# A change to a kernel

A Trainium2 kernel in Tile for eight cores. Each change is traced through the code before it is run; then its result is given, and at the end why.

## The inputs

From the reference program:

~~~python
D_MODEL = 1024
BATCH = 1
SEQ = 256
DEPTH = 2
D_MIX = D_MODEL
D_ATTN = D_MIX // 2
D_POOL = D_MIX - D_ATTN
N_HEADS = 8
HEAD_DIM = D_ATTN // N_HEADS
ROT_DIM = HEAD_DIM // 4
ROPE_THETA = 500000.0
MOBA_BLOCK = 256
MOBA_TOPK = 3
Q_CHUNK = 32
POOL_WINDOWS = (2, 4, 8, 16)
N_POOL_GROUPS = len(POOL_WINDOWS)
POOL_GROUP = D_POOL // N_POOL_GROUPS
D_IN = 3 * D_ATTN + D_POOL
N_EXPERTS = 16
N_EXPERT_GROUPS = 4
EXPERTS_PER_GROUP = N_EXPERTS // N_EXPERT_GROUPS
TOP_K = 2
D_EXPERT = 512
DEEPNORM_ALPHA = (2 * DEPTH) ** 0.25
DEEPNORM_BETA = (8 * DEPTH) ** -0.25
N_MOD = 6
LN_EPS = 1e-5
NEG_INF = -1e30
kernel_name = "hymba_moba_pool_grouped_moe_deepnorm"
_drawn_inputs = setup_float32
def setup_float32(seed: int = 0) -> dict:
    key = jax.random.key(0)
    ks = jax.random.split(key, 20)
    f32 = jnp.float32
    nrm = lambda k, shape, s: jax.random.normal(k, shape, f32) * s
    x = jax.random.normal(ks[0], (BATCH, SEQ, D_MODEL), f32)
    c = jax.random.normal(ks[1], (BATCH, D_MODEL), f32)
    w_mod = nrm(ks[2], (DEPTH, D_MODEL, N_MOD * D_MODEL), 0.5 * D_MODEL ** -0.5)
    b_mod = nrm(ks[3], (DEPTH, N_MOD * D_MODEL), 0.02)
    w_in = nrm(ks[4], (DEPTH, D_MODEL, D_IN), D_MODEL ** -0.5)
    col_scale = jnp.concatenate([jnp.ones((2 * D_ATTN,), f32),
                                 jnp.full((D_ATTN,), DEEPNORM_BETA, f32),
                                 jnp.ones((D_POOL,), f32)])
    w_in = w_in * col_scale
    w_pool = nrm(ks[5], (DEPTH, N_POOL_GROUPS, POOL_GROUP, POOL_GROUP), POOL_GROUP ** -0.5 * DEEPNORM_BETA)
    pool_scale = 1.0 + nrm(ks[6], (DEPTH, D_POOL), 0.1)
    w_out = nrm(ks[7], (DEPTH, D_MIX, D_MODEL), D_MIX ** -0.5 * DEEPNORM_BETA)
    ln1_g = 1.0 + nrm(ks[8], (DEPTH, D_MODEL), 0.05)
    ln1_b = nrm(ks[9], (DEPTH, D_MODEL), 0.02)
    w_router = nrm(ks[10], (D_MODEL, N_EXPERTS), D_MODEL ** -0.5)
    router_bias = nrm(ks[11], (N_EXPERTS,), 0.01)
    w_gate = nrm(ks[12], (DEPTH, N_EXPERTS, D_MODEL, D_EXPERT), D_MODEL ** -0.5)
    w_up = nrm(ks[13], (DEPTH, N_EXPERTS, D_MODEL, D_EXPERT), D_MODEL ** -0.5)
    w_down = nrm(ks[14], (DEPTH, N_EXPERTS, D_EXPERT, D_MODEL), D_EXPERT ** -0.5 * DEEPNORM_BETA)
    ln2_g = 1.0 + nrm(ks[15], (DEPTH, D_MODEL), 0.05)
    ln2_b = nrm(ks[16], (DEPTH, D_MODEL), 0.02)
    return {"x": x, "c": c, "w_mod": w_mod, "b_mod": b_mod, "w_in": w_in,
            "w_pool": w_pool, "pool_scale": pool_scale, "w_out": w_out,
            "ln1_g": ln1_g, "ln1_b": ln1_b, "w_router": w_router,
            "router_bias": router_bias, "w_gate": w_gate, "w_up": w_up,
            "w_down": w_down, "ln2_g": ln2_g, "ln2_b": ln2_b}
def setup_float32(seed=0):
    import zlib
    import numpy as np
    out = dict(_drawn_inputs(seed))
    spreads = {}
    factors = {'b_mod': 3.182, 'pool_scale': 6.646}
    for name, (base, spread) in spreads.items():
        noise = np.random.default_rng([zlib.crc32(name.encode()), seed]).standard_normal(out[name].shape)
        drawn = base * np.exp(spread * noise) if base else spread * noise
        out[name] = __import__('jax').numpy.asarray(drawn.astype(out[name].dtype))
    for name, factor in factors.items():
        out[name] = (out[name] * factor).astype(out[name].dtype)
    return out
def setup_inputs():
    return {k: jnp.asarray(v).astype(jnp.bfloat16) for k, v in setup_float32(0).items()}
~~~

## The kernel

This version passes the check below. Parts that the changes do not touch are left out, as marked.

~~~python
import numpy as np
import ml_dtypes
import concourse.bass as bass
from concourse import mybir
BF = mybir.dt.bfloat16
F32 = mybir.dt.float32
I32 = mybir.dt.int32
ALU = mybir.AluOpType
AF = mybir.ActivationFunctionType
AX = mybir.AxisListType
MESH = ("core_a", "core_b", "hbm")
GROUPS = [list(range(8))]
DEPTH = 2
ALPHA = float((2 * DEPTH) ** 0.25)
EPS = 1e-5
CAP = 64
WINDOW = 4
OVER = (mybir.EngineType.PE, mybir.EngineType.DVE, mybir.EngineType.Activation)
def input_shard_spec():
    return {
        "x": (None, MESH, None),
        "w_pool": (None, ("core_a", "core_b"), None, "hbm"),
        "pool_scale": (None, MESH),
        "w_gate": (None, MESH, None, None),
        "w_up": (None, MESH, None, None),
        "w_down": (None, MESH, None, None),
    }
def _tables():
# ... lines 29 to 31 left out
    ident = np.eye(128, dtype=np.float32)
# ... lines 33 to 40 left out
    sel = np.zeros((128, 2, 32), np.float32)
# ... lines 42 to 56 left out
    cb = np.concatenate([ident, strict, ones, mask, perm, sel.reshape(128, 64)], axis=1).astype(bf)
    cc = np.concatenate([cos, sin], axis=1).astype(bf)
    tok = p % 32
    blk = (tok[:, None] == tok[None, :]).astype(np.float32) / 1024.0
    iot = np.broadcast_to(np.arange(CAP, dtype=np.float32)[None, :] - 1000.0, (128, CAP))
    slot = (p % CAP).astype(np.float32)[:, None]
    cf = np.concatenate([blk, iot, slot], axis=1).astype(np.float32)
    band = np.zeros((4, 128, 2, 256), np.float32)
    for g, w in enumerate((2, 4, 8, 16)):
        m = np.zeros((256, 256), np.float64)
        for tt in range(256):
            lo = max(0, tt - w + 1)
# ... lines 69 to 72 left out
def kernel(tc, ins, outs):
    nc = tc.nc
    out = outs[0]
    V, S, T, G, SY = nc.vector, nc.scalar, nc.tensor, nc.gpsimd, nc.sync
# ... lines 77 to 79 left out
    cf_d = nc.inline_tensor(cf_np, name="tab_f")
    band_d = nc.inline_tensor(band_np, name="tab_band")
    pid = SY.partition_id()
    NOSYNC = mybir.DependencyInfo(mybir.DependencyClass.NoSync, mybir.DependencyReason.DATA)
    SYNC = mybir.DependencyInfo(mybir.DependencyClass.Sync, mybir.DependencyReason.DATA)
    with (
        tc.sbuf_pool(name="wts", bufs=1) as wp,
        tc.sbuf_pool(name="act", bufs=1) as ap_,
        tc.psum_pool(name="ps", bufs=8) as pp,
    ):
        BIG = {"xg", "hT0", "hr", "yo", "yr", "hg", "fo"}
        def sb(shape, dt, name):
            if name in BIG:
                return ap_.tile(shape, dt, name=name, tag="big", bufs=3)
            tag = name
            for suf in ("_0", "_1"):
                tag = tag.removesuffix(suf)
            if tag in ("h1", "h2", "xf", "xn"):
                tag = "hx"
            return ap_.tile(shape, dt, name=name, tag=tag)
        ncoll = [0]
        def coll(o):
            ncoll[0] += 1
            return tc.collective(replica_groups=GROUPS, shared_outs=[o[:]], sems=1, stream=f"x{ncoll[0]}")
        def ps(shape, dt=F32):
            return pp.tile(shape, dt, tag="ps", name="ps")
        bulk = []
        gate = []
        order = []
        def load(o, i, big=True):
            d = SY.dma_start(out=o, in_=i)
            if order:
                tc.add_manual_dep(d.ins, order[-1].ins.name, NOSYNC, reason="order")
            order.append(d)
            if gate:
                tc.add_manual_dep(d.ins, gate.pop().ins.name, SYNC, reason="gate")
            if big:
                if len(bulk) >= WINDOW:
                    tc.add_manual_dep(d.ins, bulk[-WINDOW].ins.name, SYNC, reason="pace")
                bulk.append(d)
            return d
        W = {}
        def load_modA(l, parts=2):
            wm = wp.tile([128, 8, 256], BF, name="wmA")
            n = 8 // parts
            for h in range(parts):
                load(wm[:, n * h:n * h + n], ins["w_mod"][l, 128 * n * h:128 * n * h + 128 * n, bass.ds(pid * 256, 256)].rearrange("(k p) f -> p k f", p=128))
            W["modA", l] = wm
        def load_modB(l):
            wm = wp.tile([128, 8, 512], BF, name="wmB")
            for h in range(4):
                load(wm[:, 2 * h:2 * h + 2], ins["w_mod"][l, 256 * h:256 * h + 256, bass.ds(pid * 512 + 2048, 512)].rearrange("(k p) f -> p k f", p=128))
            W["modB", l] = wm
        def load_in(l):
            wi = wp.tile([128, 8, 320], BF, name=f"wi{l}")
            src = ins["w_in"][l].rearrange("(k p) f -> p k f", p=128)
            for n, off in enumerate((0, 512, 1024)):
                load(wi[:, :, 64 * n:64 * n + 64], src[:, :, bass.ds(pid * 64 + off, 64)])
            load(wi[:, :, 192:320], src[:, :, bass.ds((pid // 2) * 128 + 1536, 128)])
            W["in", l] = wi
        def load_small(l):
            wpl = wp.tile([128, 64], BF, name=f"wpl{l}")
            load(wpl[:], ins["w_pool"][l, 0], False)
            psc = wp.tile([128, 1], BF, name=f"psc{l}")
            load(psc[64:128, :], ins["pool_scale"][l].rearrange("(p o) -> p o", o=1), False)
            W["pool", l] = wpl
            pscf = wp.tile([128, 1], F32, name=f"pscf{l}")
            G.tensor_copy(pscf[64:128, :], psc[64:128, :])
            W["psc", l] = pscf
        def load_ln(l):
            for nm in ("ln1_g", "ln1_b", "ln2_g", "ln2_b"):
                tl = wp.tile([128, 256], BF, name=f"{nm}{l}")
                load(tl[:], ins[nm][l].rearrange("(j o c) -> j o c", j=4, o=1).broadcast_to([4, 32, 256]), False)
                W[nm, l] = tl
        def load_out(l):
            wo = wp.tile([128, 8, 1024], BF, name=f"wo{l}")
            src = ins["w_out"][l]
            for r in range(0, 8, 2):
                load(wo[0:64, r:r + 2], src[64 * r:64 * r + 128].rearrange("(r p) d -> p r d", p=64))
                load(wo[64:128, r:r + 2], src[512 + 64 * r:512 + 64 * r + 128].rearrange("(r p) d -> p r d", p=64))
            W["out", l] = wo
        def moe_pieces(l):
            ld = []
            for key, nm in (("g", "w_gate"), ("u", "w_up"), ("d", "w_down")):
                for e in range(2):
                    t = wp.tile([128, 4, 1024] if key == "d" else [128, 8, 512], BF, name=f"w{key}{l}{e}")
                    W[key, l, e] = t
                    for h in range(4):
                        if key == "d":
                            ld.append((t[:, h:h + 1], ins[nm][l, e, 128 * h:128 * h + 128].rearrange("(k p) f -> p k f", p=128)))
                        else:
                            ld.append((t[:, 2 * h:2 * h + 2], ins[nm][l, e, 256 * h:256 * h + 256].rearrange("(k p) f -> p k f", p=128)))
            return ld
        xo = wp.tile([128, 256], BF, name="xo")
        S.dma_start(out=xo[:], in_=ins["x"][0].rearrange("t (j c) -> j t c", j=4))
        cf = wp.tile([128, cf_np.shape[1]], F32, name="cf")
        c_sb = wp.tile([8, 128], BF, name="c_sb")
        S.dma_start(out=c_sb[:], in_=ins["c"][0].rearrange("(k p) -> k p", p=128))
        cb = wp.tile([128, cb_np.shape[1]], BF, name="cb")
        S.dma_start(out=cb[:], in_=cb_d[:, :])
        S.dma_start(out=cf[:], in_=cf_d[:, :])
        load_modA(0)
        bmA = wp.tile([4, 128], BF, name="bmA")
        bmB = wp.tile([8, 128], BF, name="bmB")
        load(bmA[0:2, :], ins["b_mod"][0, bass.ds(pid * 256, 256)].rearrange("(i p) -> i p", p=128), False)
        load(bmA[2:4, :], ins["b_mod"][1, bass.ds(pid * 256, 256)].rearrange("(i p) -> i p", p=128), False)
        load_in(0)
        cc_ = wp.tile([128, cc_np.shape[1]], BF, name="cc_")
        load(cc_[:], cc_d[:, :], False)
        band = wp.tile([128, 2, 256], BF, name="band")
# ... lines 190 to 196 left out
        wr = wp.tile([128, 8, 16], BF, name="wr")
        load(wr[:], ins["w_router"].rearrange("(k p) e -> p k e", p=128), False)
        rb = wp.tile([32, 16], BF, name="rb")
# ... lines 200 to 204 left out
        ident = cb[:, 0:128]
# ... lines 206 to 209 left out
        perm = cb[:, 512:640]
        sel = cb[:, 640:704].rearrange("p (b m) -> p b m", b=2)
        cos, sin = cc_[:, 0:256], cc_[:, 256:512]
        blk = cf[:, 0:128]
        iot = cf[:, 128:128 + CAP]
        slot = cf[:, 128 + CAP:129 + CAP]
        mhalf = wp.tile([128, 1], F32, name="mhalf")
        G.memset(mhalf[:], -0.5)
        marks = []
        def moments(v, stat, name, need_sum=False):
            jk = sb([128, 256], BF, "junk")
            S.activation(jk[:], v[:], AF.Square, accum_out=stat[:, 1:2])
            if need_sum:
                jv = sb([128, 256], BF, "junkv")
                V.tensor_scalar(jv[:], v[:], 1.0, 0.0, ALU.mult, ALU.add, accum_out=stat[:, 0:1])
            sp = ps([128, 4])
            T.matmul(sp[:, 0:2], blk, stat[:, 0:2], start=True, stop=True, skip_group_check=True)
            m2 = sb([128, 1], F32, name + "m2")
            V.tensor_scalar(m2[:], sp[:, 0:1], sp[:, 0:1], -1.0, ALU.mult, ALU.mult)
            ve = sb([128, 1], F32, name + "ve")
            V.tensor_scalar(ve[:], sp[:, 1:2], m2[:], EPS, ALU.add, ALU.add)
            rs = sb([128, 1], F32, name + "rs")
            G.tensor_tensor(rs[:], ve[:], mhalf[:], ALU.pow)
            return sp[:, 0:1], rs
        def lnq(v, stat, gain, bias, outt, name, ostat=None):
            mu, rs = moments(v, stat, name)
            u = sb([128, 256], F32, "lnu")
            V.scalar_tensor_tensor(u[:], v[:], mu, gain[:], ALU.subtract, ALU.mult)
            kw = {} if ostat is None else {"accum_out": ostat[:, 0:1]}
            V.scalar_tensor_tensor(outt[:], u[:], rs[:], bias[:], ALU.mult, ALU.add, **kw)
        def transpose_q(src, name):
            tp = ps([128, 2, 128], BF)
            for hh in range(2):
                T.transpose(tp[:, hh, :], src[:, 128 * hh:128 * hh + 128], ident)
            o = sb([128, 2, 128], BF, name)
            V.tensor_copy(o[:], tp[:])
            return o
        def gather_hT(h1, name):
            h1T = transpose_q(h1, "hqT")
            hg = sb([128, 8, 256], BF, name)
            with coll(hg) as cc:
                inc = cc.remote_dma_broadcast_einops(hg[:], h1T[:].rearrange("p h t -> p (h t)"), remote_sem=cc.sems[0], repeat="R p f -> S p R f")
                cc.wait_inc(cc.sems[0], inc, acquire=[hg[:]])
            return hg[:].rearrange("p r (h j t) -> p h j r t", h=2, j=4)
        cT = ps([128, 8], BF)
# ... lines 255 to 259 left out
        cond = sb([128, 8], BF, "cond")
        V.scalar_tensor_tensor(cond[:], cth[:], 1.0, chalf[:], ALU.add, ALU.mult)
        def modmm(l, part, mo):
            n = 2 if part == "A" else 4
            wm = W["mod" + part, l]
            bm = bmA if part == "A" else bmB
            mp = ps([128, n])
            T.matmul(mp[:], bm[:, :], ident[0:2 * n, n * l:n * l + n], start=True, stop=False, skip_group_check=True)
            for k in range(8):
                for i in range(n):
                    T.matmul(mp[:, i:i + 1], wm[:, k, 128 * i:128 * i + 128], cond[:, k:k + 1],
                             start=False, stop=(k == 7), skip_group_check=True)
            V.tensor_copy(mo, mp[:])
        def modag(mo, n, name):
            ma = sb([128, 8, n], F32, name)
            with coll(ma) as cc:
                inc = cc.remote_dma_broadcast_einops(ma[:], mo[:], remote_sem=cc.sems[0], repeat="R p f -> S p R f")
                cc.wait_inc(cc.sems[0], inc, acquire=[ma[:]])
            return ma
        def modq(l, src, names):
# ... lines 280 to 284 left out
            for v, nm in enumerate(names):
# ... lines 286 to 292 left out
                if nm in ("sc1", "sc2"):
                    S.activation(q[:], qp[:], AF.Identity, bias=1.0)
                else:
                    S.copy(q[:], qp[:])
                mq[nm] = q
            return mq
        st0 = sb([128, 2], F32, "st0")
        mu0, rs0 = moments(xo, st0, "x", need_sum=True)
        xn = sb([128, 256], BF, "xn")
        V.tensor_scalar(xn[:], xo[:], mu0, rs0[:], ALU.subtract, ALU.mult)
        pk = sb([128, 130], F32, "pk")
        modmm(0, "A", pk[:, 128:130])
# ... lines 305 to 308 left out
        xa = sb([128, 8, 130], F32, "xa")
        with coll(xa) as cc:
            inc = cc.remote_dma_broadcast_einops(xa[:], pk[:], remote_sem=cc.sems[0], repeat="R p f -> S p R f")
            cc.wait_inc(cc.sems[0], inc, acquire=[xa[:]])
        xg = xa[:, :, 0:128].bitcast(BF).rearrange("p r (h j t) -> p h j r t", h=2, j=4)
        fA = sb([128, 16], F32, "fA")
# ... lines 315 to 317 left out
        hT0 = sb([128, 8, 256], BF, "hT0")
# ... lines 319 to 325 left out
        def hT_mov0(k):
            return hT0[:, k, :]
        def hT_sta0(k, b):
            return [(0, 128, hT0[:, k, 128 * b:128 * b + 128])]
        def mixer(l, hmov, hsta, hook_mid, hook):
            wi = W["in", l]
            qk = ps([128, 256])
            for k in range(8):
                mk = T.matmul(qk[:], wi[:, k, 0:128], hmov(k), start=(k == 0), stop=(k == 7))
                if k == 0 and l == 1:
                    gate.append(mk)
# ... lines 337 to 346 left out
            for b in range(2):
# ... lines 348 to 352 left out
                if b == 0:
                    for nm, o in (("k", 64), ("q", 0)):
                        rp = ps([64, 256])
                        T.matmul(rp[:], ident[:, o:o + 64], c1[:], start=True, stop=False)
                        T.matmul(rp[:], perm[:, o:o + 64], s1[:], start=False, stop=True)
                        t = sb([64, 256], BF, nm + "T")
                        (S.copy if nm == "q" else V.tensor_copy)(t[:], rp[:])
                        rope[nm] = t
            qT, kT = rope["q"], rope["k"]
            sc = []
            for b in range(2):
                n = 128 * (b + 1)
                s_ = ps([128, 256])
                T.matmul(s_[:, 0:n], qT[:, 128 * b:128 * b + 128], kT[:, 0:n], start=True, stop=False)
                T.matmul(s_[:, n - 128:n], ident, mask, start=False, stop=True)
                sc.append(s_)
            dT = ps([128, 256])
            for b in range(2):
                T.matmul(dT[:], vs[:, b, 64:192], band[:, b, :], start=(b == 0), stop=(b == 1))
            dTs = sb([128, 256], BF, "dTs")
            S.copy(dTs[:], dT[:])
            mix = ps([128, 256])
            T.matmul(mix[64:128, :], W["pool", l][:], dTs[:], start=True, stop=True)
            hook_mid()
            tp = ps([128, 3, 128], BF)
            nms = []
            for b in range(2):
                n = 128 * (b + 1)
                nm = sb([128, 1], F32, f"nm{b}")
                V.tensor_reduce(nm[:], sc[b][:, 0:n], AX.X, ALU.max, negate=True)
                nms.append(nm)
            Pn = []
            for b in range(2):
                n = 128 * (b + 1)
                P = sb([128, n], BF, f"P{b}")
                rsum = sb([128, 1], F32, f"rsum{b}")
                S.activation(P[:, 0:n], sc[b][:, 0:n], AF.Exp, bias=nms[b][:], accum_out=rsum[:])
                rr = sb([128, 1], F32, f"rr{b}")
                V.reciprocal(rr[:], rsum[:])
                pn = sb([128, n], BF, f"Pn{b}")
                V.tensor_scalar(pn[:, 0:n], P[:, 0:n], rr[:], None, ALU.mult)
                for kt in range(b + 1):
                    T.transpose(tp[:, b + kt, :], pn[:, 128 * kt:128 * kt + 128], ident)
            mixs = sb([128, 8, 32], BF, "mixs")
            mv = mixs[:].rearrange("p s t -> p (s t)")
            S.activation(mv[64:128], mix[64:128, :], AF.Copy, scale=W["psc", l][64:128, :])
            PT = sb([128, 3, 128], BF, "PT")
            V.tensor_copy(PT[:, 0:2], tp[:, 0:2])
            S.copy(PT[:, 2], tp[:, 2])
            aT = ps([64, 256])
            T.matmul(aT[:], vs[:, 0, 0:64], PT[:, 0:2, :].rearrange("p a q -> p (a q)"), start=True, stop=False)
            T.matmul(aT[:, 128:256], vs[:, 1, 0:64], PT[:, 2, :], start=False, stop=True)
# ... lines 405 to 407 left out
            with coll(mr) as cc:
                inc = cc.remote_dma_broadcast_einops(mr[:], mixs[:], remote_sem=cc.sems[0], rearrange="R p S f -> S p R f")
                cc.wait_inc(cc.sems[0], inc, acquire=[mr[:]])
            hook()
            wo = W["out", l]
# ... lines 413 to 422 left out
        def moe(l, h2, hook, hook_end):
            hr = sb([128, 8, 256], BF, "hr")
            with coll(hr) as cc:
                inc = cc.remote_dma_broadcast_einops(hr[:], h2[:], remote_sem=cc.sems[0], repeat="R (q a) c -> S (R a) q c", sizes={"a": 16})
                cc.wait_inc(cc.sems[0], inc, acquire=[hr[:]])
            h2T = transpose_q(h2, "hqT")
            lg = ps([32, 16])
# ... lines 430 to 470 left out
            with coll(ga) as cc:
                inc = cc.remote_dma_broadcast_einops(ga[:], gt[:], remote_sem=cc.sems[0],
                                                     rearrange="R (b a) (S e) -> S (R a) b e", sizes={"a": 16, "e": 2})
                cc.wait_inc(cc.sems[0], inc, acquire=[ga[:]])
            m = sb([128, 2, 2], BF, "em")
            mk = V.tensor_scalar(m[:], ga[:], 0.0, None, ALU.is_gt)
# ... lines 477 to 489 left out
            cni = sb([1, 1], I32, "cni")
            rankrow = {}
            def ranks():
                rr = ps([128, 256])
                for e in range(2):
                    es_ = slice(CAP * e, CAP * e + CAP)
                    T.matmul(rr[es_, :], m[:, 0, e:e + 1].broadcast_to([128, CAP]), so, start=True, stop=False, skip_group_check=True)
                    T.matmul(rr[es_, 128:256], m[:, 1, e:e + 1].broadcast_to([128, CAP]), strict, start=False, stop=True, skip_group_check=True)
                gp = ps([128, 256])
                for b in range(2):
                    for e in range(2):
                        T.matmul(gp[CAP * e:CAP * e + CAP, 128 * b:128 * b + 128], gb[:, b, e:e + 1].broadcast_to([128, CAP]), ident,
                                 start=True, stop=True, skip_group_check=True)
                S.copy(grow[:], gp[:])
                cn = ps([1, 2])
                for b in range(2):
                    T.matmul(cn[:], ones[:, 0:1], m[:, b, :], start=(b == 0), stop=(b == 1))
                V.tensor_reduce(cni[:], cn[:], AX.X, ALU.max)
                rankrow["rr"] = rr
            yo = sb([128, 2, 1024], BF, "yo")
            def slots(n):
                Sg = sb([128, 4, CAP], BF, "Sg")
                rkn, sln = rkm, slot
                if n:
                    rkn = sb([128, 2, 2], F32, "rkn")
                    V.tensor_scalar(rkn[:], rkm[:], -float(CAP * n), None, ALU.add)
                    sln = sb([128, 1], F32, "sln")
                    V.tensor_scalar(sln[:], slot, float(CAP * n), None, ALU.add)
                V.tensor_tensor(Sg[:], iot.unsqueeze(1).broadcast_to([128, 4, CAP]),
                                rkn[:].rearrange("p b e -> p (b e)").unsqueeze(2).broadcast_to([128, 4, CAP]), ALU.is_equal)
                xe = sb([128, 8, 2 * CAP], BF, "xe")
                for q in range(2):
                    xp = ps([128, 4, 2 * CAP])
                    for k4 in range(4):
                        k = 4 * q + k4
                        j, hh = k // 2, k % 2
                        for b in range(2):
                            T.matmul(xp[:, k4, :], hr[:, 2 * j + b, 128 * hh:128 * hh + 128],
                                     Sg[:, 2 * b:2 * b + 2, :].rearrange("p e s -> p (e s)"), start=(b == 0), stop=(b == 1))
                    (V.tensor_copy if q == 0 else S.copy)(xe[:, 4 * q:4 * q + 4, :], xp[:])
                aT = sb([128, 4, 2 * CAP], BF, "aT")
                avs = []
                for f in range(2):
                    gu = [ps([128, 256]) for _ in range(2)]
                    for k in range(8):
                        for i, key in enumerate("gu"):
                            for e in range(2):
                                T.matmul(gu[i][CAP * e:CAP * e + CAP, :], xe[:, k, CAP * e:CAP * e + CAP],
                                         W[key, l, e][:, k, 256 * f:256 * f + 256], start=(k == 0), stop=(k == 7), skip_group_check=True)
                    th = sb([128, 256], F32, f"th{f}")
                    S.activation(th[:], gu[0][:], AF.Tanh, scale=0.5)
                    V.scalar_tensor_tensor(th[:], th[:], 1.0, gu[0][:], ALU.add, ALU.mult)
                    av = sb([128, 256], BF, f"av{f}")
                    V.tensor_tensor(av[:], th[:], gu[1][:], ALU.mult)
                    avs.append(av)
                    if n == 0 and f == 0:
                        ranks()
                P = sb([128, 256], BF, "Psc")
                src = rankrow["rr"] if n == 0 else rrs
                V.scalar_tensor_tensor(P[:], src[:], sln[:] if n else sln, grow[:], ALU.is_equal, ALU.mult)
                ys = sb([128, 1024], BF, "ys")
                yp = [ps([128, 512]) for _ in range(2)]
                for f in range(2):
                    tp = ps([128, 2, 128], BF)
                    for i in range(2):
                        T.transpose(tp[:, i, :], avs[f][:, 128 * i:128 * i + 128], ident)
                    S.copy(aT[:, 2 * f:2 * f + 2], tp[:])
                    for h in range(2):
                        for mt in (2 * f, 2 * f + 1):
                            for e in range(2):
                                T.matmul(yp[h][CAP * e:CAP * e + CAP, :], aT[:, mt, CAP * e:CAP * e + CAP], W["d", l, e][:, mt, 512 * h:512 * h + 512],
                                         start=(mt == 0), stop=(mt == 3), skip_group_check=True)
                for h in range(2):
                    V.tensor_copy(ys[:, 512 * h:512 * h + 256], yp[h][:, 0:256])
                    S.copy(ys[:, 512 * h + 256:512 * h + 512], yp[h][:, 256:512])
                for h in range(2):
                    for b in range(2):
                        op = ps([128, 512])
                        T.matmul(op[:], P[:, 128 * b:128 * b + 128], ys[:, 512 * h:512 * h + 512], start=True, stop=True)
                        dst = yo[:, b, 512 * h:512 * h + 512]
                        if n:
                            V.tensor_tensor(dst, dst, op[:], ALU.add)
                        else:
                            (V.tensor_copy if b == 0 else S.copy)(dst, op[:])
            slots(0)
            S.copy(rrs[:], rankrow["rr"][:])
            cnt = nc.values_load(cni[:], engines=OVER, min_val=0, max_val=256)
            with tc.If(cnt > CAP, preferred_fallthrough_block=False):
                slots(1)
                with tc.If(cnt > 2 * CAP, preferred_fallthrough_block=False):
                    slots(2)
                    slots(3)
            hook()
            yr = sb([128, 2, 1024], BF, "yr")
            with coll(yr) as cc:
                inc = cc.remote_dma_broadcast_einops(yr[:].rearrange("p b d -> p (b d)"), yo[:].rearrange("p b d -> p (b d)"), remote_sem=cc.sems[0],
                                                     rearrange="R (S a) f -> S (R a) f", sizes={"a": 16})
                cc.wait_inc(cc.sems[0], inc, acquire=[yr[:]])
            y = ps([128, 256])
            for b in range(2):
                for j in range(4):
                    T.matmul(y[32 * j:32 * j + 32, :], sel[:, b, :], yr[:, b, 256 * j:256 * j + 256],
                             start=(b == 0), stop=(b == 1), skip_group_check=True)
            hook_end()
            return y
        def residual(xq, y, gt, gn, bn, outt, name, ostat=None):
            t = sb([128, 256], F32, "rest")
            marks.append(V.tensor_tensor(t[:], y[:], gt[:], ALU.mult))
            v = sb([128, 256], F32, "resv")
            stat = sb([128, 2], F32, name + "st")
            V.scalar_tensor_tensor(v[:], xq[:], ALPHA, t[:], ALU.mult, ALU.add, accum_out=stat[:, 0:1])
            lnq(v, stat, gn, bn, outt, name, ostat)
        mqs = [{}, {}]
        rest1 = []
        hold = {}
        def hook_b0():
            mo = sb([128, 4], F32, "moB0")
            modmm(0, "B", mo[:])
            hold["B0"] = modag(mo, 4, "maB0")
        def hook_q0():
            mqs[0].update(modq(0, hold["B0"][:], ("g1", "sh2", "sc2", "g2")))
        def hook_mm1():
            mo = hold["mo1"] = sb([128, 6], F32, "mo1")
            modmm(1, "A", mo[:, 0:2])
            modmm(1, "B", mo[:, 2:6])
        def hook_1():
            hold["1"] = modag(hold["mo1"], 6, "ma1")
        def hook_q1():
            hook_1()
            mqs[1].update(modq(1, hold["1"][:, :, 0:2], ("sh1", "sc1")))
            mqs[1].update(modq(1, hold["1"][:, :, 2:6], ("g1", "sh2", "sc2", "g2")))
        def nohook():
            pass
        xq = xo
        hmov, hsta = hT_mov0, hT_sta0
        for l in range(DEPTH):
            mq = mqs[l]
            y = mixer(l, hmov, hsta, *((hook_b0, hook_q0) if l == 0 else (nohook, nohook)))
            x1 = sb([128, 256], F32, f"x1_{l}")
            st1 = sb([128, 2], F32, "st1")
            residual(xq, y, mq["g1"], W["ln1_g", l], W["ln1_b", l], x1, "a", st1)
            h2 = sb([128, 256], BF, f"h2_{l}")
            lnq(x1, st1, mq["sc2"], mq["sh2"], h2, "b")
            y2 = moe(l, h2, *((hook_mm1, hook_q1) if l == 0 else (nohook, nohook)))
            if l + 1 < DEPTH:
                x2 = sb([128, 256], F32, f"x2_{l}")
                st2 = sb([128, 2], F32, "st2")
                residual(x1, y2, mq["g2"], W["ln2_g", l], W["ln2_b", l], x2, "c", st2)
                gate.append(marks[-1])
                load_in(1)
                load_small(1)
# ... lines 641 to 647 left out
            else:
                xf = sb([128, 256], BF, "xf")
                residual(x1, y2, mq["g2"], W["ln2_g", l], W["ln2_b", l], xf, "c")
                fo = sb([128, 8, 256], BF, "fo")
                with coll(fo) as cc:
                    inc = cc.remote_dma_broadcast_einops(fo[:], xf[:], remote_sem=cc.sems[0], repeat="R p f -> S p R f")
                    cc.wait_inc(cc.sems[0], inc, acquire=[fo[:]])
                for j in range(4):
                    SY.dma_start(out=out[0, :, 256 * j:256 * j + 256].rearrange("(r t) c -> t r c", t=32), in_=fo[32 * j:32 * j + 32])
~~~

## The check

Each version is built for the chip and then run in the instruction-level simulator with its race detector on. The run must end, and the outputs must be finite and agree with the reference within bounds. A version can fail by a data race, a semaphore race, a deadlock, NaN or inf, wrong values, a read of memory that it has not written, or a refusal by the build. The simulator fills memory that was never written with NaN and refuses most reads of bytes that still belong to an earlier tile. Tile gives a tile its slot at its first write; tiles of one tag take their slots in the order in which the code first writes them, while other ready work may be reordered; a deadlock over slots is found when the kernel is built. The race detector takes semaphore waits and drains, with what follows from them, as order. Queue order serves between TensorE's matmuls and transposes, except in the row-tile case below; on another engine it does not order a compute instruction's write after an earlier compute instruction's read, whatever the distance. It also counts as data races, when nothing orders them, two engines on one PSUM bank and 32-partition quadrant, reads included; two matmuls from different row tiles of one tiling mode into one bank and quadrant; and two Pool instructions in which different Q7 cores both read or both write the same 16 partitions, the cores being counted from each operand's start partition. A wait on an engine's compute instruction covers its earlier compute instructions. Most reads of SBUF or PSUM bytes last written under another tensor's name are refused, padding included.

## Change 1, to the kernel above

~~~diff
--- before.py
+++ after.py
@@ -60,7 +60,7 @@
     blk = (tok[:, None] == tok[None, :]).astype(np.float32) / 1024.0
     iot = np.broadcast_to(np.arange(CAP, dtype=np.float32)[None, :] - 1000.0, (128, CAP))
     slot = (p % CAP).astype(np.float32)[:, None]
-    cf = np.concatenate([blk, iot, slot], axis=1).astype(np.float32)
+    cf = np.concatenate([blk, iot, slot, np.broadcast_to(np.array([[0.0, EPS * 256, 0.0]]), (128, 3))], axis=1).astype(np.float32)
     band = np.zeros((4, 128, 2, 256), np.float32)
     for g, w in enumerate((2, 4, 8, 16)):
         m = np.zeros((256, 256), np.float64)
@@ -87,10 +87,10 @@
         tc.sbuf_pool(name="act", bufs=1) as ap_,
         tc.psum_pool(name="ps", bufs=8) as pp,
     ):
-        BIG = {"xg", "hT0", "hr", "yo", "yr", "hg", "fo"}
+        BIG = {"xa", "hT0", "hr", "yov", "yo", "yr", "hg", "fo"}
         def sb(shape, dt, name):
             if name in BIG:
-                return ap_.tile(shape, dt, name=name, tag="big", bufs=3)
+                return ap_.tile(shape, dt, name=name, tag="big", bufs=4)
             tag = name
             for suf in ("_0", "_1"):
                 tag = tag.removesuffix(suf)
@@ -101,8 +101,11 @@
         def coll(o):
             ncoll[0] += 1
             return tc.collective(replica_groups=GROUPS, shared_outs=[o[:]], sems=1, stream=f"x{ncoll[0]}")
+        over = []
         def ps(shape, dt=F32):
-            return pp.tile(shape, dt, tag="ps", name="ps")
+            if over:
+                return pp.tile(shape, dt, tag="po", name="po", bufs=2)
+            return pp.tile(shape, dt, tag="ps", name="ps", bufs=6)
         bulk = []
         gate = []
         order = []
@@ -143,9 +146,7 @@
             psc = wp.tile([128, 1], BF, name=f"psc{l}")
             load(psc[64:128, :], ins["pool_scale"][l].rearrange("(p o) -> p o", o=1), False)
             W["pool", l] = wpl
-            pscf = wp.tile([128, 1], F32, name=f"pscf{l}")
-            G.tensor_copy(pscf[64:128, :], psc[64:128, :])
-            W["psc", l] = pscf
+            W["psc", l] = psc
         def load_ln(l):
             for nm in ("ln1_g", "ln1_b", "ln2_g", "ln2_b"):
                 tl = wp.tile([128, 256], BF, name=f"{nm}{l}")
@@ -177,7 +178,7 @@
         S.dma_start(out=c_sb[:], in_=ins["c"][0].rearrange("(k p) -> k p", p=128))
         cb = wp.tile([128, cb_np.shape[1]], BF, name="cb")
         S.dma_start(out=cb[:], in_=cb_d[:, :])
-        S.dma_start(out=cf[:], in_=cf_d[:, :])
+        G.dma_start(out=cf[:], in_=cf_d[:, :])
         load_modA(0)
         bmA = wp.tile([4, 128], BF, name="bmA")
         bmB = wp.tile([8, 128], BF, name="bmB")
@@ -213,6 +214,7 @@
         blk = cf[:, 0:128]
         iot = cf[:, 128:128 + CAP]
         slot = cf[:, 128 + CAP:129 + CAP]
+        epsr = cf[:, 129 + CAP:132 + CAP]
         mhalf = wp.tile([128, 1], F32, name="mhalf")
         G.memset(mhalf[:], -0.5)
         marks = []
@@ -222,12 +224,12 @@
             if need_sum:
                 jv = sb([128, 256], BF, "junkv")
                 V.tensor_scalar(jv[:], v[:], 1.0, 0.0, ALU.mult, ALU.add, accum_out=stat[:, 0:1])
-            sp = ps([128, 4])
-            T.matmul(sp[:, 0:2], blk, stat[:, 0:2], start=True, stop=True, skip_group_check=True)
-            m2 = sb([128, 1], F32, name + "m2")
-            V.tensor_scalar(m2[:], sp[:, 0:1], sp[:, 0:1], -1.0, ALU.mult, ALU.mult)
+            V.tensor_scalar(stat[:, 2:3], stat[:, 0:1], -1.0, None, ALU.mult)
+            sp = ps([128, 3])
+            T.matmul(sp[:], blk, epsr, start=True, stop=False, skip_group_check=True)
+            T.matmul(sp[:], blk, stat[:], start=False, stop=True, skip_group_check=True)
             ve = sb([128, 1], F32, name + "ve")
-            V.tensor_scalar(ve[:], sp[:, 1:2], m2[:], EPS, ALU.add, ALU.add)
+            V.tensor_scalar(ve[:], sp[:, 0:1], sp[:, 2:3], sp[:, 1:2], ALU.mult, ALU.add)
             rs = sb([128, 1], F32, name + "rs")
             G.tensor_tensor(rs[:], ve[:], mhalf[:], ALU.pow)
             return sp[:, 0:1], rs
@@ -267,9 +269,10 @@
             T.matmul(mp[:], bm[:, :], ident[0:2 * n, n * l:n * l + n], start=True, stop=False, skip_group_check=True)
             for k in range(8):
                 for i in range(n):
-                    T.matmul(mp[:, i:i + 1], wm[:, k, 128 * i:128 * i + 128], cond[:, k:k + 1],
-                             start=False, stop=(k == 7), skip_group_check=True)
+                    mk = T.matmul(mp[:, i:i + 1], wm[:, k, 128 * i:128 * i + 128], cond[:, k:k + 1],
+                                  start=False, stop=(k == 7), skip_group_check=True)
             V.tensor_copy(mo, mp[:])
+            return mk
         def modag(mo, n, name):
             ma = sb([128, 8, n], F32, name)
             with coll(ma) as cc:
@@ -296,7 +299,7 @@
                     S.copy(q[:], qp[:])
                 mq[nm] = q
             return mq
-        st0 = sb([128, 2], F32, "st0")
+        st0 = sb([128, 3], F32, "st0")
         mu0, rs0 = moments(xo, st0, "x", need_sum=True)
         xn = sb([128, 256], BF, "xn")
         V.tensor_scalar(xn[:], xo[:], mu0, rs0[:], ALU.subtract, ALU.mult)
@@ -327,6 +330,9 @@
             return hT0[:, k, :]
         def hT_sta0(k, b):
             return [(0, 128, hT0[:, k, 128 * b:128 * b + 128])]
+        mqs = [{}, {}]
+        rest1 = []
+        hold = {}
         def mixer(l, hmov, hsta, hook_mid, hook):
             wi = W["in", l]
             qk = ps([128, 256])
@@ -359,13 +365,13 @@
                         (S.copy if nm == "q" else V.tensor_copy)(t[:], rp[:])
                         rope[nm] = t
             qT, kT = rope["q"], rope["k"]
-            sc = []
-            for b in range(2):
+            sc = {}
+            for b in (1, 0):
                 n = 128 * (b + 1)
                 s_ = ps([128, 256])
                 T.matmul(s_[:, 0:n], qT[:, 128 * b:128 * b + 128], kT[:, 0:n], start=True, stop=False)
                 T.matmul(s_[:, n - 128:n], ident, mask, start=False, stop=True)
-                sc.append(s_)
+                sc[b] = s_
             dT = ps([128, 256])
             for b in range(2):
                 T.matmul(dT[:], vs[:, b, 64:192], band[:, b, :], start=(b == 0), stop=(b == 1))
@@ -374,15 +380,16 @@
             mix = ps([128, 256])
             T.matmul(mix[64:128, :], W["pool", l][:], dTs[:], start=True, stop=True)
             hook_mid()
+            pscf = sb([128, 1], F32, f"pscf_{l}")
+            V.tensor_copy(pscf[64:128, :], W["psc", l][64:128, :])
             tp = ps([128, 3, 128], BF)
-            nms = []
-            for b in range(2):
+            nms = {}
+            for b in (1, 0):
                 n = 128 * (b + 1)
                 nm = sb([128, 1], F32, f"nm{b}")
                 V.tensor_reduce(nm[:], sc[b][:, 0:n], AX.X, ALU.max, negate=True)
-                nms.append(nm)
-            Pn = []
-            for b in range(2):
+                nms[b] = nm
+            for b in (1, 0):
                 n = 128 * (b + 1)
                 P = sb([128, n], BF, f"P{b}")
                 rsum = sb([128, 1], F32, f"rsum{b}")
@@ -395,7 +402,7 @@
                     T.transpose(tp[:, b + kt, :], pn[:, 128 * kt:128 * kt + 128], ident)
             mixs = sb([128, 8, 32], BF, "mixs")
             mv = mixs[:].rearrange("p s t -> p (s t)")
-            S.activation(mv[64:128], mix[64:128, :], AF.Copy, scale=W["psc", l][64:128, :])
+            S.activation(mv[64:128], mix[64:128, :], AF.Copy, scale=pscf[64:128, :])
             PT = sb([128, 3, 128], BF, "PT")
             V.tensor_copy(PT[:, 0:2], tp[:, 0:2])
             S.copy(PT[:, 2], tp[:, 2])
@@ -501,12 +508,15 @@
                         T.matmul(gp[CAP * e:CAP * e + CAP, 128 * b:128 * b + 128], gb[:, b, e:e + 1].broadcast_to([128, CAP]), ident,
                                  start=True, stop=True, skip_group_check=True)
                 S.copy(grow[:], gp[:])
+                S.copy(rrs[:], rr[:])
                 cn = ps([1, 2])
                 for b in range(2):
                     T.matmul(cn[:], ones[:, 0:1], m[:, b, :], start=(b == 0), stop=(b == 1))
                 V.tensor_reduce(cni[:], cn[:], AX.X, ALU.max)
                 rankrow["rr"] = rr
-            yo = sb([128, 2, 1024], BF, "yo")
+            yov = sb([128, 2, 2, 512], BF, "yov")
+            V.memset(yov[:], 0.0)
+            yo = sb([128, 2, 2, 512], BF, "yo")
             def slots(n):
                 Sg = sb([128, 4, CAP], BF, "Sg")
                 rkn, sln = rkm, slot
@@ -518,16 +528,16 @@
                 V.tensor_tensor(Sg[:], iot.unsqueeze(1).broadcast_to([128, 4, CAP]),
                                 rkn[:].rearrange("p b e -> p (b e)").unsqueeze(2).broadcast_to([128, 4, CAP]), ALU.is_equal)
                 xe = sb([128, 8, 2 * CAP], BF, "xe")
-                for q in range(2):
-                    xp = ps([128, 4, 2 * CAP])
-                    for k4 in range(4):
-                        k = 4 * q + k4
+                for q in range(4):
+                    xp = ps([128, 2, 2 * CAP])
+                    for k4 in range(2):
+                        k = 2 * q + k4
                         j, hh = k // 2, k % 2
                         for b in range(2):
                             T.matmul(xp[:, k4, :], hr[:, 2 * j + b, 128 * hh:128 * hh + 128],
                                      Sg[:, 2 * b:2 * b + 2, :].rearrange("p e s -> p (e s)"), start=(b == 0), stop=(b == 1))
-                    (V.tensor_copy if q == 0 else S.copy)(xe[:, 4 * q:4 * q + 4, :], xp[:])
-                aT = sb([128, 4, 2 * CAP], BF, "aT")
+                    (V.tensor_copy if q % 2 == 0 else S.copy)(xe[:, 2 * q:2 * q + 2, :], xp[:])
+                o_ = "o" if n else ""
                 avs = []
                 for f in range(2):
                     gu = [ps([128, 256]) for _ in range(2)]
@@ -536,72 +546,90 @@
                             for e in range(2):
                                 T.matmul(gu[i][CAP * e:CAP * e + CAP, :], xe[:, k, CAP * e:CAP * e + CAP],
                                          W[key, l, e][:, k, 256 * f:256 * f + 256], start=(k == 0), stop=(k == 7), skip_group_check=True)
-                    th = sb([128, 256], F32, f"th{f}")
+                    th = sb([128, 256], F32, ("lnu", "resv")[f])
                     S.activation(th[:], gu[0][:], AF.Tanh, scale=0.5)
                     V.scalar_tensor_tensor(th[:], th[:], 1.0, gu[0][:], ALU.add, ALU.mult)
-                    av = sb([128, 256], BF, f"av{f}")
+                    av = sb([128, 256], BF, f"av{f}{o_}")
                     V.tensor_tensor(av[:], th[:], gu[1][:], ALU.mult)
                     avs.append(av)
                     if n == 0 and f == 0:
                         ranks()
-                P = sb([128, 256], BF, "Psc")
+                P = sb([128, 256], BF, "Psc" + o_)
                 src = rankrow["rr"] if n == 0 else rrs
                 V.scalar_tensor_tensor(P[:], src[:], sln[:] if n else sln, grow[:], ALU.is_equal, ALU.mult)
-                ys = sb([128, 1024], BF, "ys")
-                yp = [ps([128, 512]) for _ in range(2)]
-                for f in range(2):
+                ops = []
+                if n == 0:
+                    cnt = nc.values_load(cni[:], engines=OVER, min_val=0, max_val=256)
+                    with tc.If(cnt > CAP, preferred_fallthrough_block=False):
+                        over.append(1)
+                        slots(1)
+                        with tc.If(cnt > 2 * CAP, preferred_fallthrough_block=False):
+                            slots(2)
+                            slots(3)
+                    over.clear()
+                aT = sb([128, 4, 2 * CAP], BF, "aT")
+                ys = sb([128, 1024], BF, "ys_%d" % (n > 0))
+                yp = []
+                def turn(f):
                     tp = ps([128, 2, 128], BF)
                     for i in range(2):
                         T.transpose(tp[:, i, :], avs[f][:, 128 * i:128 * i + 128], ident)
                     S.copy(aT[:, 2 * f:2 * f + 2], tp[:])
+                def down(f):
+                    if not yp:
+                        yp.extend(ps([128, 512]) for _ in range(2))
                     for h in range(2):
                         for mt in (2 * f, 2 * f + 1):
                             for e in range(2):
                                 T.matmul(yp[h][CAP * e:CAP * e + CAP, :], aT[:, mt, CAP * e:CAP * e + CAP], W["d", l, e][:, mt, 512 * h:512 * h + 512],
                                          start=(mt == 0), stop=(mt == 3), skip_group_check=True)
+                turn(0)
+                if n == 0:
+                    down(0)
+                    turn(1)
+                    for i in range(4):
+                        op = ps([128, 512])
+                        T.matmul(op[:], ident, yov[:, i // 2, i % 2], start=True, stop=False, skip_group_check=True)
+                        ops.append(op)
+                else:
+                    turn(1)
+                    down(0)
+                down(1)
                 for h in range(2):
                     V.tensor_copy(ys[:, 512 * h:512 * h + 256], yp[h][:, 0:256])
                     S.copy(ys[:, 512 * h + 256:512 * h + 512], yp[h][:, 256:512])
                 for h in range(2):
                     for b in range(2):
-                        op = ps([128, 512])
-                        T.matmul(op[:], P[:, 128 * b:128 * b + 128], ys[:, 512 * h:512 * h + 512], start=True, stop=True)
-                        dst = yo[:, b, 512 * h:512 * h + 512]
+                        op = ops[2 * h + b] if n == 0 else ps([128, 512])
+                        T.matmul(op[:], P[:, 128 * b:128 * b + 128], ys[:, 512 * h:512 * h + 512], start=(n > 0), stop=True, skip_group_check=(n == 0))
                         if n:
-                            V.tensor_tensor(dst, dst, op[:], ALU.add)
+                            V.tensor_tensor(yov[:, h, b], yov[:, h, b], op[:], ALU.add)
                         else:
-                            (V.tensor_copy if b == 0 else S.copy)(dst, op[:])
+                            (V.tensor_copy if b == 0 else S.copy)(yo[:, h, b], op[:])
             slots(0)
-            S.copy(rrs[:], rankrow["rr"][:])
-            cnt = nc.values_load(cni[:], engines=OVER, min_val=0, max_val=256)
-            with tc.If(cnt > CAP, preferred_fallthrough_block=False):
-                slots(1)
-                with tc.If(cnt > 2 * CAP, preferred_fallthrough_block=False):
-                    slots(2)
-                    slots(3)
             hook()
-            yr = sb([128, 2, 1024], BF, "yr")
-            with coll(yr) as cc:
-                inc = cc.remote_dma_broadcast_einops(yr[:].rearrange("p b d -> p (b d)"), yo[:].rearrange("p b d -> p (b d)"), remote_sem=cc.sems[0],
-                                                     rearrange="R (S a) f -> S (R a) f", sizes={"a": 16})
-                cc.wait_inc(cc.sems[0], inc, acquire=[yr[:]])
+            yr = sb([128, 2, 2, 512], BF, "yr")
+            with tc.collective(replica_groups=GROUPS, shared_outs=[yr[:]], sems=2, stream=f"y{l}") as cc:
+                inc = [cc.remote_dma_broadcast_einops(yr[:, h].rearrange("p b d -> p (b d)"), yo[:, h].rearrange("p b d -> p (b d)"),
+                                                      remote_sem=cc.sems[h], rearrange="R (S a) f -> S (R a) f", sizes={"a": 16}) for h in range(2)]
+                for h in range(2):
+                    cc.wait_inc(cc.sems[h], inc[h], acquire=[yr[:, h]])
             y = ps([128, 256])
-            for b in range(2):
-                for j in range(4):
-                    T.matmul(y[32 * j:32 * j + 32, :], sel[:, b, :], yr[:, b, 256 * j:256 * j + 256],
-                             start=(b == 0), stop=(b == 1), skip_group_check=True)
+            for j in range(4):
+                for b in range(2):
+                    mk = T.matmul(y[32 * j:32 * j + 32, :], sel[:, b, :], yr[:, j // 2, b, 256 * (j % 2):256 * (j % 2) + 256],
+                                  start=(b == 0), stop=(b == 1), skip_group_check=True)
+                    if j == b == 0 and l == 0:
+                        tc.add_manual_dep(mk.ins, hold["mm"].ins.name, NOSYNC, reason="order")
             hook_end()
             return y
         def residual(xq, y, gt, gn, bn, outt, name, ostat=None):
             t = sb([128, 256], F32, "rest")
             marks.append(V.tensor_tensor(t[:], y[:], gt[:], ALU.mult))
             v = sb([128, 256], F32, "resv")
-            stat = sb([128, 2], F32, name + "st")
+            stat = sb([128, 3], F32, name + "st")
             V.scalar_tensor_tensor(v[:], xq[:], ALPHA, t[:], ALU.mult, ALU.add, accum_out=stat[:, 0:1])
             lnq(v, stat, gn, bn, outt, name, ostat)
-        mqs = [{}, {}]
-        rest1 = []
-        hold = {}
         def hook_b0():
             mo = sb([128, 4], F32, "moB0")
             modmm(0, "B", mo[:])
@@ -611,7 +639,7 @@
         def hook_mm1():
             mo = hold["mo1"] = sb([128, 6], F32, "mo1")
             modmm(1, "A", mo[:, 0:2])
-            modmm(1, "B", mo[:, 2:6])
+            hold["mm"] = modmm(1, "B", mo[:, 2:6])
         def hook_1():
             hold["1"] = modag(hold["mo1"], 6, "ma1")
         def hook_q1():
@@ -626,14 +654,14 @@
             mq = mqs[l]
             y = mixer(l, hmov, hsta, *((hook_b0, hook_q0) if l == 0 else (nohook, nohook)))
             x1 = sb([128, 256], F32, f"x1_{l}")
-            st1 = sb([128, 2], F32, "st1")
+            st1 = sb([128, 3], F32, "st1")
             residual(xq, y, mq["g1"], W["ln1_g", l], W["ln1_b", l], x1, "a", st1)
             h2 = sb([128, 256], BF, f"h2_{l}")
             lnq(x1, st1, mq["sc2"], mq["sh2"], h2, "b")
             y2 = moe(l, h2, *((hook_mm1, hook_q1) if l == 0 else (nohook, nohook)))
             if l + 1 < DEPTH:
                 x2 = sb([128, 256], F32, f"x2_{l}")
-                st2 = sb([128, 2], F32, "st2")
+                st2 = sb([128, 3], F32, "st2")
                 residual(x1, y2, mq["g2"], W["ln2_g", l], W["ln2_b", l], x2, "c", st2)
                 gate.append(marks[-1])
                 load_in(1)
@@ -649,8 +677,10 @@
                 xf = sb([128, 256], BF, "xf")
                 residual(x1, y2, mq["g2"], W["ln2_g", l], W["ln2_b", l], xf, "c")
                 fo = sb([128, 8, 256], BF, "fo")
-                with coll(fo) as cc:
-                    inc = cc.remote_dma_broadcast_einops(fo[:], xf[:], remote_sem=cc.sems[0], repeat="R p f -> S p R f")
-                    cc.wait_inc(cc.sems[0], inc, acquire=[fo[:]])
+                with tc.collective(replica_groups=GROUPS, shared_outs=[fo[:]], sems=2, stream="fo") as cc:
+                    inc = [cc.remote_dma_broadcast_einops(fo[64 * h:64 * h + 64], xf[64 * h:64 * h + 64, :], remote_sem=cc.sems[h], repeat="R p f -> S p R f")
+                           for h in range(2)]
+                    for h in range(2):
+                        cc.wait_inc(cc.sems[h], inc[h], acquire=[fo[64 * h:64 * h + 64]])
                 for j in range(4):
-                    SY.dma_start(out=out[0, :, 256 * j:256 * j + 256].rearrange("(r t) c -> t r c", t=32), in_=fo[32 * j:32 * j + 32])
+                    (SY if j % 2 == 0 else S).dma_start(out=out[0, :, 256 * j:256 * j + 256].rearrange("(r t) c -> t r c", t=32), in_=fo[32 * j:32 * j + 32])
~~~

### Trace

1. The diff, hunk by hunk.
- `cf` gains columns 193 to 195, holding 0, `EPS * 256`, 0.
- `BIG` swaps "xg" for "xa", adds "yov", and tag "big" goes to 4 slots.
- `ps` splits into tag "ps" (6 banks) and tag "po" (2 banks, while `over` is set).
- `pscf` moves from a Pool copy at load time to a Vector copy in `mixer`.
- `cf` loads from the Pool queue, and `epsr` is a view of it.
- `moments` uses three columns and two matmuls, so `stat` is `[128, 3]`.
- `modmm` returns its last matmul, and `mqs`, `rest1`, `hold` move up.
- `sc` and `nms` become dicts walked 1 then 0.
- `ranks` also copies `rrs`. `yov` is zeroed and `yo` is reshaped to (h, b, 512).
- `slots` has four `xp` tiles, `th` on tags "lnu" and "resv", and "o" names. The If moves inside `slots(0)`, and `ops` is seeded from `yov`.
- `yr` and `fo` use two semaphores, `y` is reordered with a manual dependency, and the output goes through two queues.

2. Is the mean algebra right? `blk` joins the 4 partitions with equal `p % 32`, each with weight 1/1024. The `epsr` matmul gives 4·256·EPS/1024 = EPS in column 1 and 0 elsewhere. The second matmul, `start=False`, adds mean, E[x²] and −mean. `ve = sp0*sp2 + sp1` equals −mean² + E[x²] + EPS. Both matmuls cover the same 128 partitions and 3 columns, so every has_written bit is set before the add.

3. Are all three `stat` columns written? Column 1 comes from the Square's `accum_out`. Column 0 comes from `jv`, `residual` or `ostat`. Column 2 comes from the new `V.tensor_scalar`, under the same tile name. `st0`, `st1`, `st2` and `name + "st"` are all widened. Layer 0's use of `st2` lies in lines 641 to 647, which are left out. The PSUM operands of `ve` are one tensor and two pointer scalars, and the Trainium skill's PSUM page does not count pointer scalars against the one-PSUM-input limit. Legal.

4. Does `pscf` read unwritten bytes? `psc[64:128]` is loaded by DMA, `V.tensor_copy` writes `pscf[64:128]`, and the Copy reads only 64:128. Tag "pscf" serves `pscf_0` then `pscf_1`, the former released before the second mixer. Closed.

5. Does `mixer` fit 6 banks? In first-write order from the scores to aT: sc1, sc0, dT, mix, mp (layer 0), tp, aT. When tp is written, sc0, mix and mp may hold three. dT leaves by `S.copy` and mp by `V.tensor_copy`, neither needing a later bank. aT needs PT, hence both Exps done, which frees both sc tiles. The index `tp[:, b + kt]` gives 1, 2 for b=1 and 0 for b=0, as before. The three bf16 transposes each write disjoint even-length runs and accumulate nothing. The left-out projection lines are not judged.

6. Does `slots(0)` deadlock on 6 banks? The xp tiles go one after another. gu takes 2. `ranks` takes rr, gp, cn, and gu for f=1 takes 2 more: rr+gp+cn+2 = 5, with the first gu pair freed by av0. P and `rrs` then free rr. After the If: tp, yp0, yp1, tp, op0 to op3. At op3 the live set is yp0, yp1, op0, op1, op2, plus the second tp, which the `S.copy` to `aT` frees without any op. Total 2+4 = 6. `down(1)` takes no new bank, since `yp` is non-empty. The fit is exact, with no circular wait.

7. Do `slots(1)` to `slots(3)` fit 2 banks? xp goes singly; gu is 2, both freed by av before the next f. tp, tp come in turn, since here `turn(1)` precedes `down(0)`; then yp is 2, and ops follow one at a time after the `ys` copies. Had `down(0)` come first, tp would have found no bank; the `else` branch prevents that. 6+2 = 8 banks in all.

8. Does recursion overwrite SBUF tiles that `slots(0)` still needs? Of the SBUF tiles that `slots(0)` makes itself, live across the If are avs (`av0`, `av1`) and `Psc`. The inner calls use `av0o`, `av1o`, `Psco`. Sg and xe of `slots(0)` have their last reads before the If. `aT` and `ys` of `slots(0)` are first written after the If, following the inner ones; `ys_1` and `ys_0` both reduce to tag "ys". `th` shares "lnu" and "resv", whose earlier tiles end with the layer norms before `moe`, and all are `[128, 256]` F32. `rrs` is now written in `ranks`, ahead of its inner read.

9. Is the If's effect preserved? The inner calls add into `yov[:, h, b]`, zeroed by `V.memset` before. Afterwards `ops[i]` takes `yov[:, i // 2, i % 2]` through `ident`, and `P` times `ys` accumulates onto `ops[2 * h + b]`; i = 2h+b matches. Each op is its own bank with one `start=True`, so no other group clears its bits. The If's work is on PE, DVE and ACT only, matching `OVER`, and `cni` is written in `ranks` before `values_load`.

10. Do four "big" slots suffice? Order: xa, hT0, hr, yov, yo, yr, hg, then hr, yov, yo, yr, fo. yo takes xa's slot, freed by hT0's making; yr takes hT0's, freed by the mixer. hg needs hr, yov or yo, all done by then. In layer 1 hg ends in the mixer; fo takes any freed slot. Bytes: 4·4160 = 16640, against 3·4096 + 4160 = 16448. The two dropped `th` tiles give back 2048, while `av0o`, `av1o`, `Psco` take 1536. No growth of weight.

11. Do the new (h, b, d) indices agree? `yo[:, h, b]` is sent as 1024 contiguous elements per h. `y` row group j reads `yr[:, j // 2, b, 256*(j%2)...]`, that is columns 256j. Each j writes its own 32-partition quadrant, b=0 starting and b=1 adding. Four xp tiles of two k's cover k = 0 to 7.

12. Can a wait be met by the wrong increment? In `yr`, transfer h raises `sems[h]` and its wait covers `yr[:, h]`; `fo` does the same for partitions 0-63 and 64-127. Each half h has its own semaphore, as the Trainium skill's DMA page advises for each in-flight slot. Output slices j=0,1 lie in half 0 and j=2,3 in half 1. Plain DMAs from SP or ACT are HWDGE, and their destinations are disjoint.

13. Does the manual dependency close a cycle? In `load` the first argument is the later instruction, so here `y`'s first matmul follows `hold["mm"]`. `hook()` runs before that matmul and sets it for layer 0. The `modB` weights for layer 1 must be in `W` before then, so their load is coded earlier; the printed gate on layer 1 loads comes after `residual`. No printed path returns from `y` to that matmul.

14. Do the remaining operands hold? `cf` from the Pool queue is a plain DMA without cast, into a tile read only under its name. xn is packed into `xa` as before. The mqs, `rest1` and hold moves are only definitions. Nothing found.

15. No fault follows from any step. The riskiest new access is op0 to op3 seeded while both yp banks are open, at exactly six banks; the `S.copy` of the second tp in `turn(1)` closes it. Residual doubt lies in the builder's handling of 64-partition broadcasts and in the left-out lines. The forecast is a pass.

Verdict before the run: it passes the check (chance of passing: 82 in 100).

### Result

The version passed the check.

## Why change 1 passed

A near version deadlocked:

~~~text
concourse.bass_interp.DeadlockException: Deadlock detected!
Tile po_856 (needed by I-857, InstMatmult from kernel.py::576) is waiting for a slot of tag 'po' (without tag= or offset=, a tile's tag is its name) of pool 'ps' (bufs=2); all of that tag's slots are held by po_842, po_843.
If the tiles on a line above must be live at the same time, raise bufs= for their tag or give some of them another tag.
Core 0, ins I-858, InstMatmult from kernel.py::576 deadlocked waiting for instruction I-857, InstMatmult from kernel.py::576 to start in instruction I-858
[cut]
~~~

From that version to this one (the hunks that bear on the fault; one other is left out):

~~~diff
--- before.py
+++ after.py
@@ -570,15 +570,13 @@
                 aT = sb([128, 4, 2 * CAP], BF, "aT")
                 ys = sb([128, 1024], BF, "ys_%d" % (n > 0))
-                yp = [ps([128, 512]) for _ in range(2)]
-                for f in range(2):
+                yp = []
+                def turn(f):
                     tp = ps([128, 2, 128], BF)
                     for i in range(2):
                         T.transpose(tp[:, i, :], avs[f][:, 128 * i:128 * i + 128], ident)
                     S.copy(aT[:, 2 * f:2 * f + 2], tp[:])
-                    if f == 1 and n == 0:
-                        for i in range(4):
-                            op = ps([128, 512])
-                            T.matmul(op[:], ident, yov[:, i // 2, i % 2], start=True, stop=False, skip_group_check=True)
-                            ops.append(op)
+                def down(f):
+                    if not yp:
+                        yp.extend(ps([128, 512]) for _ in range(2))
                     for h in range(2):
                         for mt in (2 * f, 2 * f + 1):
@@ -586,4 +584,16 @@
                                 T.matmul(yp[h][CAP * e:CAP * e + CAP, :], aT[:, mt, CAP * e:CAP * e + CAP], W["d", l, e][:, mt, 512 * h:512 * h + 512],
                                          start=(mt == 0), stop=(mt == 3), skip_group_check=True)
+                turn(0)
+                if n == 0:
+                    down(0)
+                    turn(1)
+                    for i in range(4):
+                        op = ps([128, 512])
+                        T.matmul(op[:], ident, yov[:, i // 2, i % 2], start=True, stop=False, skip_group_check=True)
+                        ops.append(op)
+                else:
+                    turn(1)
+                    down(0)
+                down(1)
                 for h in range(2):
                     V.tensor_copy(ys[:, 512 * h:512 * h + 256], yp[h][:, 0:256])
~~~

The tightest place is the PSUM pool inside the If arm. While `over` is set, `ps` gives tiles of tag "po" with `bufs=2`.

In the near version `yp = [ps([128, 512]) for _ in range(2)]` stood before a loop that, for each f, wrote a `tp` and then matmuls into both `yp` tiles. In the arm, the first `tp` frees after `S.copy(aT[:, 2 * f:2 * f + 2], tp[:])`. The f=0 matmuls then give both slots to `yp[0]` and `yp[1]`, which stay live until the `ys` copies after f=1. The second `tp` needs a third slot, and the `yp` tiles cannot finish without the `aT` half it feeds. The message fits: `po_856` waits while `po_842` and `po_843` hold all slots. Counted from the diff's hunk header, line 576 of the near version is the `T.transpose` call, so `po_856` is a `tp`; the two holders carry consecutive numbers, as the two `yp` tiles made in one list do, and only those two stay live while a `tp` waits there.

This version's `else` branch runs `turn(1)` before `down(0)`, so both `tp` tiles have taken their slots before a `yp` tile is first written, and each `tp` frees by an `S.copy` that needs no further slot. The deciding rule, from the message and from Tile's slot-at-first-write, is that tiles live at once must fit the tag's slots.

With n == 0, `down(0)` still precedes `turn(1)`, but six "ps" slots hold two `yp`, the second `tp` until its copy, and the ops: op0 to op2 fit beside it, and op3 takes its slot.

The trace in hindsight. The forecast was right, and step 7 decided it: it named the order that would leave `tp` without a bank, which is the near version's deadlock.

Step 10's "16640, against 3·4096 + 4160 = 16448" holds. The printed tiles in `BIG` before the change are at most 4096 bytes per partition, or 12288 for three slots, and the printed `xg` is a view of `xa`, which stood outside `BIG` under its own tag at 4160. The four new slots are sized to `xa`, so growth there is 192 bytes; "No growth of weight" then follows: 2048 given back against 192 + 1536 = 1728.

Step 11 misnames one operand: the code sends `yo[:, h]`, which is 1024 elements over b and d, while `yo[:, h, b]` is 512. Its count per h is right.

Step 14's "packed into `xa` as before" rests on left-out lines, as does `modB`'s load in step 13. The pass settles the broadcast doubt of step 15 for the simulator; the chip is not run.

To carry over. When a change moves a block onto a smaller tile tag, count for each first write which tiles of that tag are still live, and check that an accumulator held open is not first written before a later scratch tile that it depends on, unless the tag still has a slot for that tile.
